# A change to a kernel

A Trainium2 kernel in raw Bass. Each change is traced through the code before it is run; then its result is given, and at the end why.

## The inputs

From the reference program:

~~~python
D_MODEL = 1024
BATCH = 1
SEQ = 512
DEPTH = 2
CTX_LEN = 256
GRID_W = 64
HEAD_DIM = 64
ROPE_BASE = 10000.0
EPS = 1e-6
NEG_INF = -1e30
GDN_HEADS = D_MODEL // 128
GDN_DIM = 64
GDN_CHUNK = 64
SHORT_CONV = 3
DIFF_HEADS = D_MODEL // 256
DIFF_DIM = 64
DIFF_VDIM = 2 * DIFF_DIM
Q_BLOCK = 128
SWA_HEADS = D_MODEL // 128
SWA_KV_HEADS = 2
SWA_GROUP = SWA_HEADS // SWA_KV_HEADS
SWA_WINDOW = 128
SWA_BLOCK = 128
HY_CH = D_MODEL // 2
HY_ORDER = 2
HY_BANDS = 16
HY_EMB = 1 + 2 * HY_BANDS
HY_HID = 64
HY_MIN_DECAY = math.log(1e-2) / 1.5
HY_MAX_DECAY = math.log(1e-2) / 0.3
D_FF = ((8 * D_MODEL // 3 + 127) // 128) * 128
FFN_CONV = 3
N_MOD = 6
AB_SPLITS = (3 * GDN_HEADS * GDN_DIM, GDN_HEADS * GDN_DIM, 2 * GDN_HEADS, 2 * GDN_HEADS,
             DIFF_HEADS * 2 * DIFF_DIM, DIFF_HEADS * 2 * DIFF_DIM, DIFF_HEADS * DIFF_VDIM)
AB_OUT = GDN_HEADS * GDN_DIM + DIFF_HEADS * DIFF_VDIM
CD_OUT = SWA_HEADS * HEAD_DIM + HY_CH
~~~

The reference program's inputs, by name, type and shape:

~~~text
x: float32 [1, 512, 1024]
c: float32 [1, 1024]
ctx: float32 [1, 256, 1024]
c_ctx: float32 [1024]
w_mod: float32 [2, 1024, 6144]
b_mod: float32 [2, 6144]
norm_g: float32 [2, 4, 1024]
ffn_w_up: float32 [2, 1024, 5632]
ffn_conv: float32 [2, 3, 5632]
ffn_w_down: float32 [2, 2816, 1024]
ab_w_in: float32 [1, 1024, 3616]
ab_w_out: float32 [1, 1024, 1024]
gdn_conv: float32 [1, 3, 1536]
gdn_a_log: float32 [1, 2, 8]
gdn_dt_bias: float32 [1, 2, 8]
gdn_norm_g: float32 [1, 64]
diff_lambda: float32 [1, 4, 64]
diff_norm_g: float32 [1, 128]
cd_w_in: float32 [1, 1024, 2304]
cd_w_out: float32 [1, 1024, 1024]
swa_sink: float32 [1, 8]
hy_conv: float32 [1, 3, 1536]
hy_w1: float32 [1, 33, 64]
hy_b1: float32 [1, 64]
hy_w2: float32 [1, 64, 64]
hy_b2: float32 [1, 64]
hy_w3: float32 [1, 64, 2048]
hy_freq: float32 [1, 2, 64]
hy_bias: float32 [1, 2, 512]
~~~

## The kernel

This version passes the check below. Parts that the changes do not touch are left out, as marked.

~~~python
import math
from contextlib import ExitStack
import numpy as np
import concourse.bass as bass
from concourse import mybir
F32 = mybir.dt.float32
ALU = mybir.AluOpType
ACT = mybir.ActivationFunctionType
AX = mybir.AxisListType
D = 1024
KT = D // 128
N_X, N_Z = 512, 256
N_ALL = N_X + N_Z
TX, TZ = N_X // 128, N_Z // 128
TT = TX + TZ
D_FF = 2816
FT = D_FF // 128
EPS = 1e-6
HEAD = 64
# ... lines 20 to 23 left out
CX, CZ = N_X // CHUNK, N_Z // CHUNK
# ... lines 25 to 64 left out
    both = lambda a: np.tile(a, (2, 1))
    two = lambda fwd, bwd: both(np.concatenate([fwd, bwd], axis=1))
# ... lines 67 to 102 left out
class Core:
    def __init__(self, nc, a, ctx):
        self.nc, self.a, self.ctx = nc, a, ctx
        self.at = 0
        self.mem = ctx.enter_context(nc.sbuf_tensor("mem", [128, 53200], F32))
        self.ps = ctx.enter_context(nc.psum_tensor("banks", [128, 8, 512], F32))
# ... lines 109 to 117 left out
        self.stat = self.room(256)
# ... lines 119 to 138 left out
    def issue(self, sp, stage, freed, ahead=RING, earlier=None):
        lo, hi = self.range_of[stage]
        for n in range(self.issued, min(hi + ahead, len(self.loads))):
            if n - RING >= lo:
                sp.wait_ge(*freed(n - RING - lo))
            elif earlier:
# ... lines 145 to 166 left out
    def link(ins):
        count[0] += 1
        ins.then_inc(sem, 1)
        eng.wait_ge(sem, count[0])
# ... lines 171 to 179 left out
    def sem(name):
        c.spent.append(c.nc.alloc_semaphore(f"{name}_{n}"))
        return c.spent[-1]
# ... lines 183 to 197 left out
class Modulation:
    LOADS = 6 * 4
    def __init__(self, c, l):
        self.c, self.l = c, l
        o = c.arena_size - 3072
        self.mod, self.bias = c.arena[:, o:o + 1536], c.arena[:, o + 1536:o + 3072]
        self.gain = c.small[:, 0:512]
        self.weights = c.arena[:, o - 2048:o].rearrange("p (k n) -> p k n", k=2)
    def load_biases(self, eng, came):
        a, l = self.c.a, self.l
        for g in range(4):
            for r in range(2):
                p = slice(32 * g + r, 32 * g + r + 1)
                eng.dma_start(self.bias[p, :].rearrange("p (i n) -> p i n", i=6),
                              a["b_mod"][l:l + 1, :].rearrange("a (i g n) -> a i g n", i=6, g=4)[:, :, g, :])\
                    .then_inc(came, 16)
    def load_gains(self, eng, came):
        a, l = self.c.a, self.l
        for g in range(4):
            for r in range(2):
                p = slice(32 * g + r, 32 * g + r + 1)
# ... lines 219 to 231 left out
    def drain(self, i, bank):
        c = self.c
        for g in range(4):
            p = slice(32 * g, 32 * g + 2)
            last = c.nc.vector.tensor_tensor(self.mod[p, 256 * i:256 * i + 256], c.ps[p, bank, 0:256],
                                             self.bias[p, 256 * i:256 * i + 256], ALU.add)
# ... lines 238 to 248 left out
        both = chunks(w)
# ... lines 250 to 267 left out
def project_features(c, name, n_tiles, dst, kind, z=N_Z, taps=None, cols=256, ahead=RING):
    nc = c.nc
    st, sem = stage(c)
    lo, _ = c.range_of[name]
    ht = ht_view(c)
    per = cols // 128
# ... lines 274 to 278 left out
    with st, nc.Block() as block:
        product, drained, done, last_out = sem("product"), sem("drained"), sem("done"), sem("last_out")
        rotated, dve_chain = sem("rotated"), sem("dve_chain")
# ... lines 282 to 312 left out
        def _(act):
# ... lines 314 to 316 left out
            for n in range(n_tiles):
                act.wait_ge(product, n + 1)
                px, pz = c.ps[:, 2 * (n % slots), :], c.ps[:, 2 * (n % slots) + 1, 0:z]
                if kind == "rope":
                    if n >= 2:
                        act.wait_ge(done, n - 1)
                    nc.scalar.activation(raw[:, n % 2, :], px, ACT.Copy).then_inc(drained, 1)
                elif conv:
                    nc.scalar.activation(dst[:, n, 0:N_X], px, ACT.Identity, scale=taps(1, n)).then_inc(drained, 1)
                else:
                    nc.scalar.activation(dst[:, n, 0:N_X], px, ACT.Silu if kind == "silu" else ACT.Copy)\
                        .then_inc(drained, 1)
                if z:
                    if conv:
                        nc.scalar.activation(dst[:, n, N_X:N_X + z], pz, ACT.Identity,
                                             scale=taps(1, n)).then_inc(drained, 1)
                    else:
                        nc.scalar.activation(dst[:, n, N_X:N_X + z], pz, ACT.Silu if kind == "silu" else ACT.Copy)\
# ... lines 335 to 340 left out
        def _(dve):
            link = chain(dve, dve_chain)
            for n in range(n_tiles):
# ... lines 344 to 346 left out
                    dve.wait_ge(rotated, n + 1)
                    link(nc.vector.tensor_tensor(turned_sin[:, n % 2, :], c.ps[:, 6 + n % 2, :], c.tab["sin"], ALU.mult))
                    nc.vector.tensor_tensor(dst[:, n, 0:N_X], turned_cos[:, n % 2, :], turned_sin[:, n % 2, :],
                                            ALU.add).then_inc(done, 1)
                elif conv:
                    dve.wait_ge(drained, per_tile * (n + 1))
                    convolve(c, link, dst[:, n, :], c.ps[:, 2 * (n % slots), :], c.ps[:, 2 * (n % slots) + 1, :], z,
                             lambda t: taps(t, n)).then_inc(done, 1)
def convolve(c, link, y, px, pz, z, tap):
    v = c.nc.vector
    parts = [(y[:, 0:N_X], px, N_X)] + ([(y[:, N_X:N_X + z], pz, z)] if z else [])
    for out, src, n in parts:
        step = v.scalar_tensor_tensor(out[:, 1:n], src[:, 0:n - 1], tap(0), out[:, 1:n], ALU.mult, ALU.add)
        if n == parts[-1][2]:
            link(step)
    for out, src, n in parts:
        step = v.scalar_tensor_tensor(out[:, 0:n - 1], src[:, 1:n], tap(2), out[:, 0:n - 1], ALU.mult, ALU.add)
    return step
def outc(c):
    return c.arena[:, 0:KT * N_ALL].rearrange("p (k t) -> p k t", k=KT)
def diff_buffers(c):
    o = KT * N_ALL
    qk = c.arena[:, o:o + 8 * N_ALL].rearrange("p (k t) -> p k t", k=8)
    v = c.arena[:, o + 8 * N_ALL:o + 8 * N_ALL + TT * 512].rearrange("p (t e) -> p t e", t=TT)
    return qk, v, o + 8 * N_ALL + TT * 512
def diff_attention(c):
    nc = c.nc
    st, sem = stage(c)
    qk, v, o = diff_buffers(c)
    out = outc(c)
    prob = c.arena[:, o:o + 6 * N_ALL].rearrange("p (b s m) -> p b s m", b=3, s=2)
    o += 6 * N_ALL
# ... lines 379 to 385 stand in the diff
    n_units = len(units)
# ... lines 387 to 396 stand in the diff
        def keys(u):
# ... lines 398 to 413 stand in the diff
                    pe.wait_ge(turned_sb, u)
                for m in keys(u):
                    last = nc.tensor.transpose(turn[:, m * 128:(m + 1) * 128],
                                               prob[:, u % 3, 0, m * 128:(m + 1) * 128], c.tab["ident"])
                last.then_inc(turned_ps, 1)
            def values(u):
                pe.wait_ge(turned_sb, u + 1)
                if u >= 2:
# ... lines 422 to 437 stand in the diff
                pe.wait_ge(normed, h + 1)
                if h >= 2:
                    pe.wait_ge(written, h - 1)
                for t in range(TT):
                    last = nc.tensor.transpose(flat[:, (h % 2) * 1024 + t * 128:(h % 2) * 1024 + (t + 1) * 128],
                                               by_unit[:, h * TT + t, :], c.tab["ident"])
                last.then_inc(back, 1)
        @block.scalar
        def _(act):
            link = chain(act, act_chain)
            def exps(u, s):
                first = units[u][2]
# ... lines 450 to 461 stand in the diff
                    if u >= 2:
                        act.wait_ge(valued, u - 1)
# ... lines 464 to 480 stand in the diff
                                     scale=c.stat[:, 204:205]).then_inc(written, 1)
        @block.vector
        def _(dve):
# ... lines 484 to 513 stand in the diff
                                        .to_broadcast([128, TT, 128]), ALU.mult).then_inc(normed, 1)
def gdn_buffers(c):
    o = KT * N_ALL
    qkv = c.arena[:, o:o + 12 * N_ALL].rearrange("p (k t) -> p k t", k=12)
    gate = c.arena[:, o + 12 * N_ALL:o + 16 * N_ALL].rearrange("p (k t) -> p k t", k=4)
    return qkv, gate, o + 16 * N_ALL
SMALL = ("g", "beta", "gc", "exp_gc", "exp_tail", "exp_last", "beta_exp_gc", "work")
def small(c, name):
    i = SMALL.index(name)
    return c.small[:, 96 * i:96 * i + 96]
def chunk_of(step, direction):
    if step < CZ:
        return N_X + CHUNK * (step if direction == 0 else CZ - 1 - step)
    return CHUNK * (step - CZ if direction == 0 else CX - 1 - (step - CZ))
def head_norm(c, buf, tiles, n_sum, extra, finish, sq, root):
    nc = c.nc
    st, sem = stage(c)
    sq, root = (ap.rearrange("p (b t) -> p b t", t=N_ALL) for ap in (sq, root))
    flat = c.ps.rearrange("p b n -> p (b n)")
    with st, nc.Block() as block:
        squared, summed, logged, rooted, dve_chain = \
            (sem(n) for n in ("squared", "summed", "logged", "rooted", "dve_chain"))
        @block.tensor
        def _(pe):
            for n in range(len(tiles)):
                pe.wait_ge(squared, n + 1)
                if n >= 4:
                    pe.wait_ge(logged, n - 3)
                s = (n % 4) * 2
                nc.tensor.matmul(c.ps[:, s, :], c.tab["heads"], sq[:, n % 2, 0:N_X], start=True, stop=True)
                nc.tensor.matmul(c.ps[:, s + 1, 0:N_Z], c.tab["heads"], sq[:, n % 2, N_X:N_ALL],
                                 start=True, stop=True).then_inc(summed, 1)
        @block.scalar
        def _(act):
            def square(n):
                if n < len(tiles):
                    if n >= 2:
                        act.wait_ge(summed, n - 1)
                    nc.scalar.activation(sq[:, n % 2, :], buf[:, tiles[n], :], ACT.Square).then_inc(squared, 1)
            square(0)
            for n in range(len(tiles)):
                square(n + 1)
                act.wait_ge(summed, n + 1)
                nc.scalar.activation(root[:, n, :], flat[:, (n % 4) * 1024:(n % 4) * 1024 + N_ALL],
                                     ACT.Ln, bias=EPS, scale=1.0 / n_sum).then_inc(logged, 1)
            for n in range(len(tiles)):
                act.wait_ge(logged, n + 1)
                nc.scalar.activation(root[:, n, :], root[:, n, :], ACT.Exp, bias=extra(n),
                                     scale=-0.5).then_inc(rooted, 1)
        @block.vector
        def _(dve):
            link = chain(dve, dve_chain)
            for n in range(len(tiles)):
                dve.wait_ge(rooted, n + 1)
# ... lines 568 to 579 left out
def chunk_products(c):
    nc = c.nc
    st, sem = stage(c)
# ... lines 583 to 585 left out
    bank = lambda g, what: c.ps[:, 4 * (g % 2) + what, :]
    groups = N_ALL // 128
    q_and_k = qkv.rearrange("p (u k) t -> p k u t", u=3)[:, :, 0:2]
    def place(copy, g, what, cross):
        for chunk in range(2):
            hh = 1 - chunk if cross else chunk
            t = slice(128 * g + 64 * chunk, 128 * g + 64 * chunk + 64)
            src = bank(g, what)[64 * chunk:64 * chunk + 64, :].rearrange("p (v h e) -> p v h e", v=4, h=2)[:, :, hh]
            last = copy((k_rows, v)[what][64 * hh:64 * hh + 64, :, t], src)
        return last
    with st, nc.Block() as block:
        turned, multiplied, dve_drained, act_drained = (sem(n) for n in ("turned", "multiplied", "dve_drained", "act_drained"))
        @block.tensor
        def _(pe):
            for g in range(groups):
# ... lines 601 to 606 left out
                last.then_inc(turned, 1)
                for half in range(2):
                    t = slice(128 * g + 64 * half, 128 * g + 64 * half + 64)
                    for p in range(4):
                        for hh in range(2):
                            pa = slice(64 * hh, 64 * hh + 64)
# ... lines 613 to 617 left out
        def _(act):
            for g in range(groups):
                act.wait_ge(turned, g + 1)
                copy = lambda dst, src: nc.scalar.activation(dst, src, ACT.Copy)
                place(copy, g, 0, False)
                place(copy, g, 1, False).then_inc(act_drained, 1)
        @block.vector
        def _(dve):
            for g in range(groups):
                dve.wait_ge(act_drained, g + 1)
                place(nc.vector.tensor_copy, g, 0, True)
                place(nc.vector.tensor_copy, g, 1, True)
                dve.wait_ge(multiplied, g + 1)
                for half in range(2):
                    t = slice(128 * g + 64 * half, 128 * g + 64 * half + 64)
# ... lines 633 to 638 left out
class DeltaBuffers:
    def __init__(self, c):
        qkv, _, o = gdn_buffers(c)
        x, z = (ap.rearrange("p t d -> p (t d)") for ap in (c.x, c.z))
        cut = lambda ap, at: [ap[:, i:i + 512] for i in range(at, ap.shape[1] - 511, 512)]
        pool = cut(c.arena, o + 4 * N_ALL) + cut(c.ring, 4 * N_ALL) + [c.tab["cos"], c.tab["sin"]] + idle_tables(c)
        pool += cut(x, 0) + cut(z, 0)
        take = lambda n: [pool.pop() for _ in range(n)]
        self.q, self.k, self.v = (qkv[:, 4 * i:4 * i + 4, :] for i in range(3))
        self.kd, self.Y, self.S, self.T, self.X, self.D = (take(2) for _ in range(6))
        self.A, self.E, self.qd = (take(4) for _ in range(3))
        self.g_tri, self.kept, self.r, self.k_tail = take(4)
        self.v_new = self.r
def delta_rule(c):
    nc = c.nc
    st, sem = stage(c)
# ... lines 655 to 668 left out
    halves = (slice(0, 64), slice(64, 128))
    NL = len(LEVELS)
    PE_STEPS, DVE_STEPS = 2 + 2 * NL, 2 + 3 * NL
    first = lambda s: s < CZ // 2 or CZ <= s < CZ + CX // 2
    GR, LEVEL, REC, OUT = 0, (1, 2), (3, 4), 5
    blocks = [(p, pa, slice(64 * p, 64 * p + 64)) for p in range(4) for pa in halves]
    both = [(pa, slice(64 * n, 64 * n + 64)) for n in range(8) for pa in halves]
    pair = lambda b: (2 * b, 2 * b + 1) if 0 <= b < STEPS // 2 else None
    with st, nc.Block() as block:
# ... lines 678 to 681 left out
        qk_ready, inverse, out_ps, out_added = (sem(n) for n in ("qk_ready", "inverse", "out_ps", "out_added"))
        level_ps, level_sb, less_eye, of_four = ([sem(f"{n}{i}") for i in range(2)]
                                                 for n in ("level_ps", "level_sb", "less_eye", "of_four"))
        state, v_ready, kept = (sem(n) for n in ("state", "v_ready", "kept"))
# ... lines 686 to 688 left out
        def _(pe):
# ... lines 690 to 696 left out
            def products(i, lhs, rhs):
                for pa, fr in both:
                    last = mm(c.ps[pa, LEVEL[i], fr], lhs[pa, fr], rhs[pa, fr], start=True, stop=True)
                last.then_inc(level_ps[i], 1)
            def square(s):
                pe.wait_ge(level_sb[s % 2], DVE_STEPS * (s // 2) + 1)
                products(s % 2, m.X[s % 2], m.T[s % 2])
# ... lines 704 to 710 left out
            def correction(s, n):
                pe.wait_ge(level_sb[s % 2], DVE_STEPS * (s // 2) + 4 + 3 * n)
                products(s % 2, m.X[s % 2], m.T[s % 2])
# ... lines 714 to 721 left out
            def new_values(s):
                pe.wait_ge(inverse, s + 1)
# ... lines 724 to 801 left out
        def _(act):
            f = nc.scalar.activation
            def row_decay(s):
# ... lines 805 to 807 left out
                f(m.qd[s % 4], c.ps[:, GR, :], ACT.Exp).then_inc(decays_q, 1)
            def decay(s):
                f(m.E[s % 4], m.E[s % 4], ACT.Abs).then_inc(abs_done, 1)
                act.wait_ge(abs_done, s + 1)
                f(m.E[s % 4], m.E[s % 4], ACT.Exp, scale=-1.0).then_inc(decays, 1)
            def inverse_of_four(s):
                act.wait_ge(level_ps[s % 2], PE_STEPS * (s // 2) + 2)
                f(m.D[s % 2], c.ps[:, LEVEL[s % 2], :], ACT.Copy).then_inc(of_four[s % 2], 1)
            def values(s):
                for r in range(2):
                    act.wait_ge(v_ps[r], s + 1)
                f(m.v_new.rearrange("p (u n) -> p u n", u=2), c.ps[:, REC[0]:REC[1] + 1, 0:256], ACT.Copy).then_inc(v_ready, 1)
            def keep_output(s):
                if first(s):
                    act.wait_ge(out_ps, s + 1)
                    for r in range(2):
                        last = f(chunk(out, s, r), pairs(half(c.ps[:, OUT, :], r)), ACT.Copy)
                    last.then_inc(out_added, 1)
            for b in range(-2, STEPS // 2):
                now, ahead, later = pair(b), pair(b + 1), pair(b + 2)
                if now:
                    values(now[0])
# ... lines 830 to 837 left out
                if now:
                    values(now[1])
# ... lines 840 to 844 left out
        def _(pool):
# ... lines 846 to 856 left out
            def below_four(s):
# ... lines 858 to 860 left out
                tt(four(m.X[s % 2]), four(m.A[s % 4]), mask(0), ALU.mult).then_inc(n_ready, 1)
            def from_eye(s):
                pool.wait_ge(n_ready, s + 1)
                if s >= 2:
                    pool.wait_ge(inverse, s - 1)
                tt(eight(m.D[s % 2]), eye, eight(m.X[s % 2]), ALU.subtract).then_inc(less_eye[s % 2], 1)
# ... lines 867 to 883 left out
            def scale_inverse(s):
# ... lines 885 to 888 left out
                tt(eight(m.Y[s % 2]), eight(m.D[s % 2]), rows("beta", s), ALU.mult).then_inc(inverse, 1)
# ... lines 890 to 894 left out
            def keep_state(s):
                pool.wait_ge(state, s + 1)
                tt(eight(m.kept), eight(m.S[s % 2]), rows("exp_last", s), ALU.mult).then_inc(kept, 1)
# ... lines 898 to 930 left out
        def _(dve):
# ... lines 932 to 941 left out
            def turn_four(s):
                dve.wait_ge(n_ready, s + 1)
                v.transpose(m.T[s % 2], m.X[s % 2]).then_inc(level_sb[s % 2], 1)
# ... lines 945 to 947 left out
            def turn_inverse_of_four(s):
                dve.wait_ge(of_four[s % 2], s // 2 + 1)
                v.transpose(m.X[s % 2], m.D[s % 2]).then_inc(level_sb[s % 2], 1)
# ... lines 951 to 957 left out
            def turn(s, n):
                dve.wait_ge(level_sb[s % 2], DVE_STEPS * (s // 2) + 5 + 3 * n)
                v.transpose(m.X[s % 2], m.D[s % 2]).then_inc(level_sb[s % 2], 1)
# ... lines 961 to 965 left out
            def states(s):
                for r in range(2):
                    dve.wait_ge(state_ps[r], s + 1)
                dve.wait_ge(kept, s + 1)
# ... lines 970 to 972 left out
                v.tensor_tensor(by_bank(m.S[(s + 1) % 2]), by_bank(m.kept), c.ps[:, REC[0]:REC[1] + 1, 0:256],
# ... lines 974 to 1045 left out
    st, sem = stage(c)
# ... lines 1047 to 1068 left out
def mix_and_up(c, l, z, name, src):
    nc, a = c.nc, c.a
    st, sem = stage(c)
    tiles = list(range(TT if z else TX))
    last_pair = len(tiles) - 2
    units = [(j, t) for p in tiles[::2] for j in range(4) for t in (p, p + 1)]
# ... lines 1075 to 1083 left out
    junk, wide_junk = c.arena[:, o + 4 * D:o + 4 * D + 256], c.small[:, 0:D]
    rstd, norm_rstd = c.stat[:, 0:TT], c.stat[:, 16:16 + TT]
    squares = branch_squares(c, 4)
    early, late = ((0, N_X), (N_X, N_ALL)) if z else ((0, 256), (256, N_X))
    with st, nc.Block() as block:
        product, act_out, dve_out, squared = (sem(n) for n in ("product", "act_out", "dve_out", "squared"))
        summed, rooted, scaled_branch, added = (sem(n) for n in ("summed", "rooted", "scaled_branch", "added"))
        norm_rooted, scaled, turned, act_norm, dve_norm = (sem(n) for n in ("norm_rooted", "scaled", "turned",
                                                                          "act_norm", "dve_norm"))
        act_chain, up_product, drained, convolved, gated, done, dve_chain = \
            (sem(n) for n in ("act_chain", "up_product", "drained", "convolved", "gated", "done", "dve_chain"))
# ... lines 1095 to 1099 left out
        def _(pe):
# ... lines 1101 to 1110 left out
            def turn(i):
# ... lines 1112 to 1118 left out
                last.then_inc(turned, 1)
# ... lines 1120 to 1167 left out
        def _(act):
            f = nc.scalar.activation
            square_link, link = chain(act, squared), chain(act, act_chain)
            def keep(n):
                j, t = units[n]
                act.wait_ge(product, n + 1)
                if t >= 4:
                    act.wait_ge(turned, t - 3)
                f(y[:, t % 4, 256 * j:256 * j + 256], c.ps[:, unit_banks[n % 4], 0:256], ACT.Copy).then_inc(act_out, 1)
# ... lines 1177 to 1180 left out
            def branch_root(i):
                act.wait_ge(summed, i + 1)
                f(rstd[:, i:i + 1], rstd[:, i:i + 1], ACT.Sqrt, bias=EPS, scale=1.0 / D).then_inc(rooted, 1)
            def norm_root(i):
                act.wait_ge(added, i + 1)
                link(f(wide_junk, token_tile(c, i), ACT.Square, accum_out=norm_squares(c)[:, i:i + 1]))
                f(norm_rstd[:, i:i + 1], norm_squares(c)[:, i:i + 1], ACT.Sqrt, bias=EPS, scale=1.0 / D).then_inc(norm_rooted, 1)
            def modulate(i):
                act.wait_ge(turned, i + 1)
# ... lines 1190 to 1210 left out
            for n in range(FT):
                for half in range(2):
# ... lines 1213 to 1217 left out
                    f(dst[:, 0:N_X], c.ps[:, bank, :], ACT.Identity, scale=middle_tap(n, half)).then_inc(drained, 1)
                    if z:
                        f(dst[:, N_X:n_all], c.ps[:, bank + 1, 0:z], ACT.Identity,
                          scale=middle_tap(n, half)).then_inc(drained, 1)
# ... lines 1222 to 1225 left out
        def _(dve):
# ... lines 1227 to 1229 left out
            def keep(n):
                j, t = units[n]
                dve.wait_ge(product, n + 1)
                if t >= 4:
                    dve.wait_ge(turned, t - 3)
                v.tensor_copy(y[:, t % 4, 256 * j:256 * j + 256], c.ps[:, unit_banks[n % 4], 0:256]).then_inc(dve_out, 1)
            def sum_squares(i):
                dve.wait_ge(squared, per_pair * (i // 2) + 7 + i % 2)
                v.reduce_sum(rstd[:, i:i + 1], squares[:, i, :], AX.X).then_inc(summed, 1)
            def add(i):
                dve.wait_ge(rooted, i + 1)
# ... lines 1241 to 1245 left out
            def scale(i):
# ... lines 1247 to 1249 left out
            def modulate(i):
                dve.wait_ge(turned, i + 1)
# ... lines 1252 to 1288 left out
class Spread:
    def __init__(self, c, l, sem):
        self.c, self.l, self.m = c, l, Modulation(c, l)
        self.turned, self.columns, self.gate_rows, self.gate, self.gates_dve, self.gates_act = (
            sem(n) for n in ("columns_turned", "columns", "gate_rows", "gate", "gates_dve", "gates_act"))
    def turn_columns(self, half, banks):
# ... lines 1295 to 1302 left out
        last.then_inc(self.turned, 1)
    def keep_columns(self, dve, half, banks):
        c = self.c
        v = c.nc.vector
        dve.wait_ge(self.turned, half + 1)
# ... lines 1308 to 1348 left out
class RowChain:
    def __init__(self, c, sem, n_chunks, ht=None, y=None):
# ... lines 1351 to 1353 left out
        self.rstd, self.norm_rstd = c.stat[:, 0:TT], c.stat[:, 16:16 + TT]
        self.junk = c.small[:, 512:512 + 128]
        names = ("squared", "summed", "rooted", "inverted", "gated", "added", "norm_squared", "norm_rooted", "norm_inverted",
                 "scaled", "turned", "act_norm", "dve_norm")
        (self.squared, self.summed, self.rooted, self.inverted, self.gated, self.added, self.norm_squared, self.norm_rooted,
         self.norm_inverted, self.scaled, self.turned, self.act_norm, self.dve_norm) = (sem(n) for n in names)
    def sum_squares(self, dve, i, squared):
        dve.wait_ge(self.squared, squared)
        self.c.nc.vector.reduce_sum(self.rstd[:, i:i + 1], self.squares[:, i, :], AX.X).then_inc(self.summed, 1)
    def branch_root(self, act, i):
        act.wait_ge(self.summed, i + 1)
        self.c.nc.scalar.activation(self.rstd[:, i:i + 1], self.rstd[:, i:i + 1], ACT.Sqrt, bias=EPS,
                                    scale=1.0 / D).then_inc(self.rooted, 1)
    def add(self, dve, i):
        c, y = self.c, self.y
        v = c.nc.vector
        dve.wait_ge(self.rooted, i + 1)
        v.reciprocal(self.rstd[:, i:i + 1], self.rstd[:, i:i + 1]).then_inc(self.inverted, 1)
# ... lines 1372 to 1376 left out
    def norm_root(self, act, i, ready=None):
        c = self.c
        act.wait_ge(*(ready or (self.added, i + 1)))
        c.nc.scalar.activation(self.y[:, i, :], token_tile(c, i), ACT.Square,
                               accum_out=norm_squares(c)[:, i:i + 1]).then_inc(self.norm_squared, 1)
        act.wait_ge(self.norm_squared, i + 1)
        c.nc.scalar.activation(self.norm_rstd[:, i:i + 1], norm_squares(c)[:, i:i + 1], ACT.Sqrt, bias=EPS,
                               scale=1.0 / D).then_inc(self.norm_rooted, 1)
    def scale(self, dve, i):
        v = self.c.nc.vector
        dve.wait_ge(self.norm_rooted, i + 1)
        v.reciprocal(self.norm_rstd[:, i:i + 1], self.norm_rstd[:, i:i + 1]).then_inc(self.norm_inverted, 1)
# ... lines 1389 to 1391 left out
    def turn(self, pe, i, banks, depth=1):
# ... lines 1393 to 1400 left out
        last.then_inc(self.turned, 1)
    def modulate_act(self, act, i, banks):
        c = self.c
        act.wait_ge(self.turned, i + 1)
# ... lines 1405 to 1409 left out
    def modulate_dve(self, dve, i, banks):
        c = self.c
        dve.wait_ge(self.turned, i + 1)
# ... lines 1413 to 1418 left out
class Down:
    CHUNKS, BANKS = 8, 4
    def __init__(self, c, l, groups, sem, rows, side=None):
        self.c, self.rows, self.side = c, rows, side
        self.lo = c.range_of[f"down{l}"][0]
        self.units = [(u, j, t) for u, group in enumerate(groups) for j in range(self.CHUNKS) for t in group]
# ... lines 1425 to 1458 left out
    def keep_act(self, act, n):
        _, j, t = self.units[n]
        act.wait_ge(self.product, n + 1)
        self.c.nc.scalar.activation(self.rows.y[:, t, 128 * j:128 * j + 128], self.c.ps[:, n % self.n_banks, 0:128],
                                    ACT.Copy).then_inc(self.act_out, 1)
# ... lines 1464 to 1474 left out
    def square(self, act, n):
# ... lines 1476 to 1479 left out
        self.c.nc.scalar.activation(self.rows.junk, self.rows.y[:, t, 128 * j:128 * j + 128], ACT.Square,
                                    accum_out=self.rows.squares[:, t, j:j + 1]).then_inc(self.rows.squared, 1)
class Features:
    def __init__(self, c, name, n_tiles, dst, kind, sem, banks, z=0, taps=None, cols=256, work=None, turn_banks=(6, 7)):
        self.c, self.name, self.n_tiles, self.dst, self.kind, self.z, self.taps = c, name, n_tiles, dst, kind, z, taps
        self.turn_banks = turn_banks
        self.lo, self.per, self.banks, self.cols = c.range_of[name][0], cols // 128, banks, cols
        self.per_tile = 2 if z else 1
        names = ("product", "drained", "done", "rotated", "chain")
        self.product, self.drained, self.done, self.rotated, self.dve_chain = (sem(f"{name}_{n}") for n in names)
# ... lines 1490 to 1527 left out
    def scalar(self, act, between=None):
        c = self.c
        f = c.nc.scalar.activation
        for n in range(self.n_tiles):
            act.wait_ge(self.product, n + 1)
            px, pz = c.ps[:, self.bank(n)[0], :], c.ps[:, self.bank(n)[-1], 0:self.z]
            if self.kind == "rope":
                if n >= 2:
                    act.wait_ge(self.done, n - 1)
                f(self.raw[:, n % 2, :], px, ACT.Copy).then_inc(self.drained, 1)
                if self.z:
                    f(self.dst[:, n, N_X:N_X + self.z], pz, ACT.Copy).then_inc(self.drained, 1)
            else:
                f(self.dst[:, n, 0:N_X], px, ACT.Identity, scale=self.taps(1, n)).then_inc(self.drained, 1)
# ... lines 1542 to 1546 left out
        link = chain(dve, self.dve_chain)
# ... lines 1548 to 1560 left out
def down_and_project(c):
    nc, a = c.nc, c.a
    st, sem = stage(c)
# ... lines 1564 to 1575 left out
    with st, nc.Block() as block:
# ... lines 1577 to 1638 left out
        def _(act):
# ... lines 1640 to 1674 left out
            for t in range(0, TT, 2):
                act.wait_ge(v_product, t + 1)
                nc.scalar.activation(v_[:, t, :], c.ps[:, (0, 2, 4, 5)[t % 4], 0:128], ACT.Copy).then_inc(v_act, 1)
# ... lines 1678 to 1721 left out
def down_and_store(c):
    nc = c.nc
    st, sem = stage(c)
    rows = RowChain(c, sem, Down.CHUNKS)
    down = Down(c, 1, [(0, 1), (2, 3)], sem, rows)
    n_units, half = len(down.units), len(down.units) // 2
# ... lines 1728 to 1767 left out
class GdnGates:
# ... lines 1769 to 1775 left out
        self.came, self.product, self.sums, self.act_step, self.dve_step, self.rates_in = (sem(n) for n in names)
# ... lines 1777 to 1864 left out
    def exps(self, eng):
        c, f = self.c, self.c.nc.scalar.activation
        eng.wait_ge(self.dve_step, 14)
        self.act(eng, f(small(c, "exp_gc"), small(c, "gc"), ACT.Exp))
        self.act(eng, f(small(c, "exp_last"), small(c, "exp_last"), ACT.Exp))
        self.act(eng, f(small(c, "exp_tail"), small(c, "exp_tail"), ACT.Exp))
# ... lines 1871 to 1874 left out
class Lambda:
    def __init__(self, c, sem):
# ... lines 1877 to 1880 left out
        self.came, self.step, self.exped = sem("lambda_in"), sem("lambda_step"), sem("lambda_exped")
    def load(self, eng):
        c = self.c
        eng.dma_start(self.rows, c.a["diff_lambda"][0].partition_broadcast(128)).then_inc(self.came, 16)
        eng.dma_start(c.stat[:, 204:205], c.a["diff_norm_g"][0].unsqueeze(1)).then_inc(self.came, 16)
    def dot(self, eng):
# ... lines 1887 to 1890 left out
        v.tensor_reduce(self.dots, self.prod, AX.X, ALU.add).then_inc(self.step, 1)
    def exp(self, eng):
        eng.wait_ge(self.step, 2)
        self.c.nc.scalar.activation(self.dots, self.dots, ACT.Exp).then_inc(self.exped, 1)
    def join(self, eng):
        c, v = self.c, self.c.nc.vector
        eng.wait_ge(self.exped, 1)
        v.tensor_tensor(c.stat[:, 203:204], self.dots[:, 1:2], self.dots[:, 0:1], ALU.subtract).then_inc(self.step, 1)
# ... lines 1899 to 1901 left out
def first_block(c):
    nc, a = c.nc, c.a
    st, sem = stage(c)
    ht = ht_view(c)
    out = outc(c).rearrange("p k t -> p (k t)")
    qk, v_, _ = diff_buffers(c)
# ... lines 1908 to 1924 left out
    lam = Lambda(c, sem)
# ... lines 1926 to 1928 left out
    with st, nc.Block() as block:
        ident_in, table_in, rows_in, cond = sem("ident_in"), sem("table_in"), sem("rows_in"), sem("cond")
        x_in = [sem(f"x_in_{t}") for t in range(TT)]
        rows_turned, columns = sem("rows_turned"), sem("row_columns")
# ... lines 1933 to 1940 left out
        diff_qk = Features(c, "diff_qk", 8, qk, "rope", sem, [(0, 1), (2, 3)], z=N_Z, work=out[:, 0:3072], turn_banks=(6, 6))
# ... lines 1942 to 2025 left out
        def _(act):
# ... lines 2027 to 2045 left out
            for n, (j, t) in enumerate(v_units):
                if n % 2 == 0:
                    act.wait_ge(v_product, n + 1)
                    nc.scalar.activation(v_[:, t, 256 * j:256 * j + 256], c.ps[:, n % 4, 0:256], ACT.Copy).then_inc(v_act, 1)
# ... lines 2050 to 2113 left out
def cd_buffers(c):
    at = [KT * N_ALL]
# ... lines 2116 to 2125 left out
    prob = take(3 * 640).rearrange("p (b m) -> p b m", b=3)
    turned = take(4 * 640).rearrange("p (b m) -> p b m", b=4)
    return out, q, k, k2, v, prob, turned, u, work
def window_attention(c):
    nc, a = c.nc, c.a
    st, sem = stage(c)
    out, q_, k_, k2, v_, prob, turned, _, _ = cd_buffers(c)
    top, neg, total, sink_exp = (c.stat[:, 2 * i:2 * i + 2] for i in range(4))
    sink, neg_sink = c.stat[:, 16:24], c.stat[:, 24:32]
    units = [(q, h) for q in range(TX) for h in range(8)]
    n_units = len(units)
    scale = HEAD ** -0.5
    flat = c.ps.rearrange("p b n -> p (b n)")
    score = lambda u: flat[:, (u % 2) * 1024:(u % 2) * 1024 + 640]
    turn = flat[:, 2048:2048 + 640]
    window = lambda q: range(max(0, q - 1), min(TX, q + 2))
    tiles = lambda q: [TX, TX + 1] + list(window(q))
    with st, nc.Block() as block:
        names = ("sink_in", "ready", "scored", "maxed", "exped", "sink_exped", "weighed", "turned_ps", "turned_sb",
                 "valued", "written", "dve_chain")
        sink_in, ready, scored, maxed, exped, sink_exped, weighed, turned_ps, turned_sb, valued, written, dve_chain = \
# ... lines 2147 to 2151 left out
        def _(pe):
            pe.wait_ge(ready, 1)
            for i in range(n_units + 4):
                if i < n_units:
                    q, h = units[i]
                    if i >= 2:
                        pe.wait_ge(exped, i - 1)
                    pa = slice(64 * (h % 2), 64 * (h % 2) + 64)
                    lhs, keys, s = q_[pa, h // 2, q * 128:(q + 1) * 128], k2[pa, h // 4, :], score(i)
                    w = window(q)
                    first = w[0] * 128
# ... lines 2163 to 2167 left out
                    last.then_inc(scored, 1)
                if 0 <= i - 2 < n_units:
                    u = i - 2
                    q, h = units[u]
                    pe.wait_ge(weighed, u + 1)
                    if u:
                        pe.wait_ge(turned_sb, u)
# ... lines 2175 to 2177 left out
                    last.then_inc(turned_ps, 1)
                if i % 2 == 0 and 0 <= i - 4 < n_units:
                    u = i - 4
                    q, h = units[u]
                    pe.wait_ge(turned_sb, u + 2)
# ... lines 2183 to 2191 left out
                    last.then_inc(valued, 1)
        @block.scalar
        def _(act):
            for i in range(n_units + 2):
                if 0 <= i - 2 < n_units:
                    u = i - 2
                    n = len(tiles(units[u][0])) * 128
                    act.wait_ge(turned_ps, u + 1)
                    if u >= 4:
                        act.wait_ge(valued, u // 2 - 1)
                    nc.scalar.activation(turned[:, u % 4, 0:n], turn[:, 0:n], ACT.Copy).then_inc(turned_sb, 1)
                if i < n_units:
                    q, h = units[i]
                    n = len(tiles(q)) * 128
                    act.wait_ge(maxed, i + 1)
                    if i >= 3:
                        act.wait_ge(turned_ps, i - 2)
                    nc.scalar.activation(prob[:, i % 3, 0:n], score(i)[:, 0:n], ACT.Exp, bias=neg[:, i % 2:i % 2 + 1],
                                         scale=scale, accum_out=total[:, i % 2:i % 2 + 1]).then_inc(exped, 1)
                    nc.scalar.activation(sink_exp[:, i % 2:i % 2 + 1], sink[:, h:h + 1], ACT.Exp,
                                         bias=neg[:, i % 2:i % 2 + 1]).then_inc(sink_exped, 1)
        @block.vector
        def _(dve):
# ... lines 2215 to 2222 left out
            for i in range(n_units + 5):
                if i < n_units:
# ... lines 2225 to 2228 left out
                    dve.wait_ge(scored, i + 1)
# ... lines 2230 to 2236 left out
                    v.tensor_scalar(neg[:, b], top[:, b], -scale, neg_sink[:, h:h + 1], ALU.mult, ALU.min)\
                        .then_inc(maxed, 1)
                if 0 <= i - 1 < n_units:
# ... lines 2240 to 2245 left out
                    v.tensor_scalar(prob[:, u % 3, 0:n], prob[:, u % 3, 0:n], total[:, b], None, ALU.mult)\
                        .then_inc(weighed, 1)
                if i % 2 and 0 <= i - 5 < n_units:
                    u = i - 5
                    q, h = units[u]
                    dve.wait_ge(valued, u // 2 + 1)
# ... lines 2252 to 2254 left out
        at = [KT * N_X]
# ... lines 2256 to 2273 left out
def turn_tiles(c, jobs, copies=()):
    nc = c.nc
    st, sem = stage(c)
    with st, nc.Block() as block:
        turned, act_out, dve_out, copied = sem("turned"), sem("act_out"), sem("dve_out"), sem("copied")
        @block.tensor
        def _(pe):
            for n, (_, blocks) in enumerate(jobs):
# ... lines 2282 to 2285 left out
                last.then_inc(turned, 1)
# ... lines 2287 to 2304 left out
    st, sem = stage(c)
# ... lines 2306 to 2349 left out
def filter_lags(c, hy, order):
    nc = c.nc
    st, sem = stage(c)
    sq = hy.tmp
    with st, nc.Block() as block:
        product, decayed, squared, used, summed, act_chain, combined = \
# ... lines 2356 to 2405 left out
def transform(c, src, hy, values, finish, finish_pool=None, join=None):
    nc = c.nc
    st, sem = stage(c)
    with st, nc.Block() as block:
# ... lines 2410 to 2422 left out
        def _(dve):
            link = chain(dve, chained)
            for f in range(2):
                for s in range(2):
                    dve.wait_ge(product, 2 * f + s + 1)
                    dve.wait_ge(even_out, 2 * f + s + 1)
                    total, mirrored, odd = values(s, 0, f), values(s, 1, f), c.ps[:, 4 * f + 2 * s + 1, :]
# ... lines 2430 to 2454 left out
def inverse(c, hy, by_token, finish):
    nc = c.nc
    st, sem = stage(c)
    with st, nc.Block() as block:
        product, chained = sem("product"), sem("chained")
        @block.tensor
        def _(pe):
            for i in range(4):
                cut = slice(i * 128, (i + 1) * 128)
# ... lines 2464 to 2480 left out
def hyena(c):
# ... lines 2482 to 2486 left out
    def tokens_of(k, t):
        first = 256 * (t % 2) + t // 2
# ... lines 2489 to 2502 left out
        one, part, other = (hy.tmp[:, i, :] for i in (4, 5, 6))
        for mirror, total in enumerate((one, other)):
# ... lines 2505 to 2568 left out
~~~

## The check

Each version is built for the chip and then run in the instruction-level simulator with its race detector on. The run must end, and the outputs must be finite and agree with the reference within bounds. A version can fail by a data race, a semaphore race, a deadlock, NaN or inf, wrong values, a read of memory that it has not written, or a refusal by the build. The simulator fills memory that was never written with NaN and refuses most reads of bytes that still belong to an earlier tile.

## Change 1, to the kernel above

~~~diff
--- before.py
+++ after.py
@@ -379,7 +379,10 @@
     turned = c.arena[:, o:o + 2 * N_ALL].rearrange("p (b m) -> p b m", b=2)
     raw = out[:, 0:4, :]
     by_unit = raw.rearrange("p k t -> p (k t)").rearrange("p (n e) -> p n e", e=128)
-    top, neg, total, lam = (c.stat[:, i * 4:i * 4 + 4].rearrange("p (b s) -> p b s", b=2) for i in range(4))
+    top, neg = (c.stat[:, i * 4:i * 4 + 4].rearrange("p (b s) -> p b s", b=2) for i in range(2))
+    total = c.stat[:, 64:72].rearrange("p (b s) -> p b s", s=2)
+    inverse = c.stat[:, 72:80].rearrange("p (b s) -> p b s", s=2)
+    ratio = c.stat[:, 80:84]
     rstd = c.stat[:, 16:16 + 4 * TT]
     junk = c.small[:, 768:896]
     units = [(q, h, 0) for h in range(4) for q in range(TX)] + [(q, h, N_X) for h in range(4) for q in (TX, TX + 1)]
@@ -387,10 +390,13 @@
     place = lambda u: units[u][1] * TT + units[u][0]
     scale = HEAD ** -0.5
     flat = c.ps.rearrange("p b n -> p (b n)")
-    score = lambda s: flat[:, s * 1024:s * 1024 + N_ALL]
-    turn = flat[:, 2048:2048 + N_ALL]
+    def score(u, s):
+        o = 1536 * (u % 2) + N_ALL * s
+        return flat[:, o:o + N_ALL]
+    turn = flat[:, 3072:3072 + N_ALL]
+    valued_at = lambda u: flat[:, 3840 + 128 * (u % 2):3968 + 128 * (u % 2)]
     with st, nc.Block() as block:
-        scored, maxed, exped, weighed = sem("scored"), sem("maxed"), sem("exped"), sem("weighed")
+        scored, maxed, exped, weighed = [sem("scored_0"), sem("scored_1")], sem("maxed"), sem("exped"), sem("weighed")
         turned_ps, turned_sb, valued, kept = sem("turned_ps"), sem("turned_sb"), sem("valued"), sem("kept")
         rooted, normed, back, written = sem("rooted"), sem("normed"), sem("back"), sem("written")
         dve_chain, act_chain = sem("dve_chain"), sem("act_chain")
@@ -398,16 +404,19 @@
             return range(units[u][2] // 128, TT)
         @block.tensor
         def _(pe):
-            def scores(u, s):
+            def scores(u):
                 q, h, first = units[u]
-                if u:
-                    pe.wait_ge(exped, 2 * (u - 1) + s + 1)
-                r = slice(64 * s, 64 * s + 64)
-                lhs = qk[r, h, q * 128:(q + 1) * 128]
-                if not first:
-                    nc.tensor.matmul(score(s)[:, 0:N_X], lhs, qk[r, 4 + h, 0:N_X], start=True, stop=True)
-                nc.tensor.matmul(score(s)[:, N_X:N_ALL], lhs, qk[r, 4 + h, N_X:N_ALL],
-                                 start=True, stop=True).then_inc(scored, 1)
+                if u >= 2:
+                    pe.wait_ge(exped, 2 * (u - 2) + 2)
+                cut = 1024 - N_ALL
+                parts = [(1, N_X, N_ALL), (0, N_X, N_ALL)] if first else \
+                    [(0, 0, N_X), (1, 0, cut), (1, cut, N_ALL), (0, N_X, N_ALL)]
+                for s, a, b in parts:
+                    r = slice(64 * s, 64 * s + 64)
+                    last = nc.tensor.matmul(score(u, s)[:, a:b], qk[r, h, q * 128:(q + 1) * 128], qk[r, 4 + h, a:b],
+                                            start=True, stop=True)
+                    if b == N_ALL:
+                        last.then_inc(scored[s], 1)
             def turn_unit(u):
                 pe.wait_ge(weighed, u + 1)
                 if u:
@@ -422,16 +431,14 @@
                     pe.wait_ge(kept, u - 1)
                 h = units[u][1]
                 for m in keys(u):
-                    last = nc.tensor.matmul(c.ps[:, 6 + u % 2, 0:128], turned[:, u % 2, m * 128:(m + 1) * 128],
+                    last = nc.tensor.matmul(valued_at(u), turned[:, u % 2, m * 128:(m + 1) * 128],
                                             v[:, m, h * 128:(h + 1) * 128], start=m == keys(u)[0], stop=m == TT - 1)
                 last.then_inc(valued, 1)
             for i in range(n_units + 3):
                 if i < n_units:
-                    scores(i, 0)
+                    scores(i)
                 if 0 <= i - 2 < n_units:
                     turn_unit(i - 2)
-                if i < n_units:
-                    scores(i, 1)
                 if 0 <= i - 3 < n_units:
                     values(i - 3)
             for h in range(4):
@@ -450,12 +457,13 @@
                 act.wait_ge(maxed, 2 * u + s + 1)
                 if u >= 3:
                     act.wait_ge(turned_ps, u - 2)
-                nc.scalar.activation(prob[:, u % 3, s, first:N_ALL], score(s)[:, first:N_ALL], ACT.Exp,
+                nc.scalar.activation(prob[:, u % 3, s, first:N_ALL], score(u, s)[:, first:N_ALL], ACT.Exp,
                                      bias=neg[:, u % 2, s:s + 1], scale=scale,
-                                     accum_out=total[:, u % 2, s:s + 1]).then_inc(exped, 1)
+                                     accum_out=total[:, u % 4, s:s + 1]).then_inc(exped, 1)
             for i in range(n_units + 4):
                 if i < n_units:
                     exps(i, 0)
+                    exps(i, 1)
                 if 0 <= i - 2 < n_units:
                     u = i - 2
                     act.wait_ge(turned_ps, u + 1)
@@ -464,17 +472,15 @@
                     first = units[u][2]
                     nc.scalar.activation(turned[:, u % 2, first:N_ALL], turn[:, first:N_ALL],
                                          ACT.Copy).then_inc(turned_sb, 1)
-                if i < n_units:
-                    exps(i, 1)
                 if 0 <= i - 4 < n_units:
                     u = i - 4
                     act.wait_ge(valued, u + 1)
-                    nc.scalar.activation(by_unit[:, place(u), :], c.ps[:, 6 + u % 2, 0:128], ACT.Copy).then_inc(kept, 1)
+                    nc.scalar.activation(by_unit[:, place(u), :], valued_at(u), ACT.Copy,
+                                         scale=inverse[:, u % 4, 0:1]).then_inc(kept, 1)
                     act.wait_ge(kept, u + 1)
                     link(nc.scalar.activation(junk, by_unit[:, place(u), :], ACT.Square,
                                               accum_out=rstd[:, place(u):place(u) + 1]))
-            link(nc.scalar.activation(rstd, rstd, ACT.Ln, bias=EPS, scale=1.0 / 128))
-            nc.scalar.activation(rstd, rstd, ACT.Exp, scale=-0.5).then_inc(rooted, 1)
+            nc.scalar.activation(rstd, rstd, ACT.Sqrt, bias=EPS, scale=1.0 / 128).then_inc(rooted, 1)
             for h in range(4):
                 act.wait_ge(back, h + 1)
                 nc.scalar.activation(out[:, 4 + h, :], flat[:, (h % 2) * 1024:(h % 2) * 1024 + N_ALL], ACT.Copy,
@@ -484,30 +490,31 @@
             link = chain(dve, dve_chain)
             def maxima(u, s):
                 first = units[u][2]
-                dve.wait_ge(scored, 2 * u + s + 1)
-                link(nc.vector.reduce_max(top[:, u % 2, s:s + 1], score(s)[:, first:N_ALL], AX.X))
+                dve.wait_ge(scored[s], u + 1)
+                link(nc.vector.reduce_max(top[:, u % 2, s:s + 1], score(u, s)[:, first:N_ALL], AX.X))
                 if u >= 2:
                     dve.wait_ge(exped, 2 * u - 2)
                 nc.vector.tensor_scalar(neg[:, u % 2, s:s + 1], top[:, u % 2, s:s + 1], -scale, None,
                                         ALU.mult).then_inc(maxed, 1)
             for i in range(n_units + 1):
                 if i < n_units:
-                    maxima(i, 0)
+                    for s in range(2):
+                        maxima(i, s)
                 if i:
                     u = i - 1
                     first = units[u][2]
-                    b = u % 2
+                    b = u % 4
                     dve.wait_ge(exped, 2 * u + 2)
-                    link(nc.vector.reciprocal(total[:, b, :], total[:, b, :]))
-                    link(nc.vector.tensor_tensor(lam[:, b, 1:2], total[:, b, 1:2], c.stat[:, 203:204], ALU.mult))
-                    link(nc.vector.tensor_scalar(prob[:, u % 3, 1, first:N_ALL], prob[:, u % 3, 1, first:N_ALL],
-                                                 lam[:, b, 1:2], None, ALU.mult))
-                    nc.vector.scalar_tensor_tensor(prob[:, u % 3, 0, first:N_ALL], prob[:, u % 3, 0, first:N_ALL],
-                                                   total[:, b, 0:1], prob[:, u % 3, 1, first:N_ALL],
+                    if u >= 4:
+                        dve.wait_ge(kept, u - 3)
+                    link(nc.vector.reciprocal(inverse[:, b, :], total[:, b, :]))
+                    link(nc.vector.scalar_tensor_tensor(ratio[:, b:b + 1], inverse[:, b, 1:2], c.stat[:, 203:204],
+                                                        total[:, b, 0:1], ALU.mult, ALU.mult))
+                    nc.vector.scalar_tensor_tensor(prob[:, u % 3, 0, first:N_ALL], prob[:, u % 3, 1, first:N_ALL],
+                                                   ratio[:, b:b + 1], prob[:, u % 3, 0, first:N_ALL],
                                                    ALU.mult, ALU.add).then_inc(weighed, 1)
-                if i < n_units:
-                    maxima(i, 1)
             dve.wait_ge(rooted, 1)
+            link(nc.vector.reciprocal(rstd, rstd))
             for h in range(4):
                 units_of = by_unit[:, h * TT:(h + 1) * TT, :]
                 nc.vector.tensor_tensor(units_of, units_of, rstd[:, h * TT:(h + 1) * TT].unsqueeze(2)
~~~

### Trace

1. Hunks in order.
   - Hunk 1: `top, neg` stay at stat 0..7. `total` moves to stat 64..71 (4 slots × 2), `inverse` is new at 72..79, and `ratio` is new at 80..83.
   - Hunk 2: `score(u, s)` sits at PSUM float 1536·(u%2)+768·s, `turn` at 3072..3839, and `valued_at(u)` at 3840+128·(u%2). `scored` becomes two semaphores.
   - Hunk 3: `scores(u)` issues both halves in ordered parts under one `exped` wait.
   - Hunk 4: `values` writes `valued_at(u)`, and the loop has one score call.
   - Hunks 5 and 6: both `exps` run first, `accum_out` goes to `total[u % 4]`, the keep copy scales by `inverse`, and Ln/Exp becomes Sqrt.
   - Hunk 7: both maxima run first, the weights become `ratio`, a `kept` wait is added, and a final reciprocal of `rstd` is added.

2. Do the score matmuls stay inside one bank? A bank holds 512 floats, and `cut` is 1024-768=256.
   - u=0: (0,0,512) is floats 0..511, bank 0. (1,0,256) is 768..1023, bank 1. (1,256,768) is 1024..1535, bank 2. (0,512,768) is 512..767, bank 1.
   - u=1 adds 1536, so it uses banks 3, 4, 5.
   - Units with `first`=512 write 1280..1535 (bank 2) and 512..767 (bank 1).
   
   Each part is a complete start/stop group, so clearing bits in shared bank 1 destroys no data. The split is legal.

3. Are scores overwritten early? `scores(u)` waits `exped >= 2*(u-2)+2`. For u=2 that is 2, both exps of unit 0. Those exps follow `maxed`, hence the maxima reads. For u=23 it is 44, which is units 0..21. The rewritten bank triple is free. Unit u-1 is in the other triple.

4. Can DVE read bank 1 while PE still writes it? `maxima(u,0)` waits `scored[0] >= u+1`. That increment is on the last issued part, (0,512,768). The Trainium skill's TensorE page states that matmuls complete in program order, so all parts have landed. `maxima(u,1)` follows on DVE. That write-against-read conflict is closed.

5. Who reads bank 1 after that? `maxima(u,0)` increments `maxed` to 2u+1, and `exps(u,0)` waits exactly `2*u+s+1`. ACT then reads score(u,0), floats 0..767 for u=0, banks 0 and 1. DVE meanwhile goes on to `maxima(u,1)`, reading 768..1535, banks 1 and 2. Its only wait before that read is `scored[1] >= u+1`, already met. Nothing orders this read with the ACT read. All 128 partitions are involved. The Trainium skill's PSUM page says two engines on one bank and quadrant collide even when both read and the columns are disjoint. For u≥16 the ACT read is 512..767 and the DVE read 1280..1535, banks 1 and 2, so only the first sixteen units are exposed.

6. Bank 7 next. `turn` covers 3072..3839: m=0..3 in bank 6, m=4,5 in bank 7 at 3584..3839. Both `valued_at` slots, 3840..3967 and 3968..4095, are in bank 7. Does clearing bits by `start` break an accumulation? PE runs all of `values(u)` consecutively, with no transpose inside the group, so sums stay right.

7. Does anything order `values` writes with the ACT read of `turn`? Take i=5.
   - PE: `turn_unit(3)` ends with `turned_ps`=4. PE then runs `values(2)`, which waits `turned_sb >= 3`, the ACT copy of unit 2, and `kept >= 1`. Neither names the copy of unit 3.
   - ACT at i=5: after both exps it waits `turned_ps >= 4` and copies `turn[:, first:N_ALL]` of unit 3, reading 3584..3839 in bank 7.
   - `values(2)` writes 3840..3967 in bank 7.
   
   The bytes are disjoint but the bank and partitions are the same, with no path between the write and the read. The same holds at every i from 3 to 25, including units with first=512, which read exactly 3584..3839.

8. Is the other direction ordered? ACT at i=5 increments `turned_sb` to 4 after copying unit 3, then reads `valued_at(1)` at 3968..4095. PE at i=6 enters `turn_unit(4)`, which waits `weighed >= 5` and `turned_sb >= 4`. Both can be met while ACT is still in its keep copy. The transposes m=4,5 write 3584..3839 in bank 7. Here too nothing orders the pair: `kept` is awaited only in `values`, which comes after. The removed layout had `turn` in banks 4 and 5 and values in banks 6 and 7, so this contact is new.

9. Deadlock? DVE weighing of u waits `kept >= u-3`. For u=4 that is kept of unit 0, done by ACT at i=4 after `exps(4)`, whose maxima DVE issued in its iteration 4, before weighing unit 4 in iteration 5. For u=23, kept of unit 19 occurs at ACT i=23. PE at i needs exps of i-2, weighed i-2, copied i-3 and kept i-5; all come from earlier work. The loops progress.

10. Small buffers.
    - `total[u%4]` is rewritten by ACT at u after `turned_ps >= u-2`, which follows weighing of u-3 and hence u-4's reads.
    - `inverse[u%4]` is rewritten only after `kept >= u-3`, so ACT has read unit u-4.
    - ACT's read of `inverse` for u follows `valued >= u+1`, which descends from `weighed`, itself after the linked reciprocal.
    - `prob` slot u%3 is guarded by `turned_ps >= u-2`.
    
    No byte race appears. Other holders of stat 64..83 are partly in omitted lines, and stages are separate blocks in the printed code.

11. Arithmetic: (p0 + λ·t0/t1·p1)/t0 equals p0/t0 + λ·p1/t1, and scaling the token partition by `inverse[:, u%4, 0:1]` is valid after the value product. Sqrt then reciprocal equals the former power -0.5; `link` covers the reciprocal before the multiply. `scalar_tensor_tensor` with one pointer scalar and SBUF operands is legal on DVE.

12. Weighing: values, slots and progress hold, but three bank contacts have no ordering. The strongest is step 7, a TensorE write against a ScalarE read in bank 7 on each middle trip. Step 5 can come earlier, at unit 0, but is read against read. The forecast is a PSUM bank conflict reported as a data race; the doubt is whether the detector treats disjoint columns of a bank as conflicting.

Verdict before the run: it fails with a data race (chance of passing: 30 in 100).

### Result

The version failed with a data race.

~~~text
PsumBankConflict: PSUM bank conflict (core 0): PE WRITE(banks) and the earlier PE WRITE(banks) both use PSUM bank 1, partitions 0-31, and nothing orders them: the earlier instruction is PE instruction #577 and engine PE is only synchronized with PE instructions through #575. PSUM collision: two Tensor Engine matmuls from different row tiles (stationary operands at SBUF partitions 64 and 0, tiling mode 64x128) write the same PSUM bank quadrant (partitions 0-127 and 0-127) without ordering. The PE array runs different row tiles of one tiling mode concurrently; on trn2 this is NRT error 1004 (PSUM_COLLISION) at 4 or more fp32 columns per matmul and silently wrong sums at 1-2 columns.
Prior Instruction I-1265 :  PE Matmult out=[dt.float32@banks_set+768:[[4096, 128], [1, 256]]] in=[dt.float32@mem_set+3444353:[[53200, 64], [1, 256]], dt.float32@mem_set+3441281:[[53200, 64], [1, 128]]] start_tensor_calc=True stop_tensor_calc=True tile_size=(64, 128) tile_position=(64, 0) 
Current Instruction I-1267 :  PE Matmult out=[dt.float32@banks_set+512:[[4096, 128], [1, 256]]] in=[dt.float32@mem_set+40065:[[53200, 64], [1, 256]], dt.float32@mem_set+36481:[[53200, 64], [1, 128]]] start_tensor_calc=True stop_tensor_calc=True tile_size=(64, 128) tile_position=(0, 0)  update:S[scored_0_2]++1
~~~

## Trying a fix

The message sets I-1265 (stationary partition 64, floats 768..1023) against I-1267 (partition 0, floats 512..767). In `scores(0)` these are parts `(1, 0, cut)` and `(0, N_X, N_ALL)`. The new offset `N_ALL * s` in `score` puts both in bank 1. Step 4's completion order does not separate row tiles of 64 rows, and PE waits for nothing between #577 and the last part. That part must wait on `scored[1]`; six score banks leave none for padding. The same bank-sharing remains in steps 5, 7 and 8: `exps` must follow both maxima, and bank 7 needs `values(u)` after the copy of `turn_unit(u + 1)` and the keep of u-1. The latter also orders the next transposes.

~~~diff
--- before.py
+++ after.py
@@ -413,4 +413,6 @@
                     [(0, 0, N_X), (1, 0, cut), (1, cut, N_ALL), (0, N_X, N_ALL)]
                 for s, a, b in parts:
+                    if s == 0 and a == N_X:
+                        pe.wait_ge(scored[1], u + 1)
                     r = slice(64 * s, 64 * s + 64)
                     last = nc.tensor.matmul(score(u, s)[:, a:b], qk[r, h, q * 128:(q + 1) * 128], qk[r, 4 + h, a:b],
@@ -427,7 +429,7 @@
                 last.then_inc(turned_ps, 1)
             def values(u):
-                pe.wait_ge(turned_sb, u + 1)
-                if u >= 2:
-                    pe.wait_ge(kept, u - 1)
+                pe.wait_ge(turned_sb, min(u + 2, n_units))
+                if u:
+                    pe.wait_ge(kept, u)
                 h = units[u][1]
                 for m in keys(u):
@@ -455,5 +457,5 @@
             def exps(u, s):
                 first = units[u][2]
-                act.wait_ge(maxed, 2 * u + s + 1)
+                act.wait_ge(maxed, 2 * u + 2)
                 if u >= 3:
                     act.wait_ge(turned_ps, u - 2)
~~~

The wait on `scored[1]` separates the row tiles in bank 1, `maxed` at 2u+2 separates the DVE and ACT reads, and the waits in `values` leave bank 7 one engine at a time. Deadlock is the new risk: the copy of u+1 and the keep of u-1 fall in ACT trip u+3 and need only PE work issued before `values(u)`, so it should progress. Left-out users of stat 64..83 remain the doubt. Chance of passing: 80 in 100.

The patched version passed the check.

The run confirms that the patched version passes; it was not run on a chip. The `scored[1]` wait cures the reported fault. It is needed only while `first` is 0: units at `N_X` put the two parts in different banks. The `maxed` and `values` hunks also order steps 5, 7 and 8, but neither was tested alone. They give up the overlap of `exps(u, 0)` with `maxima(u, 1)` and of `values(u)` with the copy of u+1 and the keep of u-1.

## Why change 1 failed

The Trainium skill's PSUM page decides the case: different row tiles may not write one bank at the same time, and software has to order them. The removed layout gave s=0 banks 0 and 1 and s=1 banks 2 and 3, so the two row tiles shared none. The fault is real on a chip wherever the two writes overlap in time: the page reports the collision at 4 or more fp32 columns per matmul.

The trace in hindsight. The outcome was reached by a wrong cause: steps 5, 7 and 8 named other pairs, and step 12 ranked step 7 first.

Step 2 is false in "The split is legal." It put both parts in bank 1 but tested only the clearing of bits, not the row tiles at partitions 0 and 64. Step 12's "three bank contacts have no ordering" omits this one, and also `values(u)` writing bank 7 while the keep of u-1 may read it.

Steps 5, 7 and 8 hold against the code, but no run reported them. The patched version orders them: `exps` waits `2 * u + 2`, and `values` waits `min(u + 2, n_units)` on `turned_sb` and `u` on `kept`. Step 8's "`kept` is awaited only in `values`" is true of PE's own waits alone: the weighing waits for it too, and `turn_unit(4)` inherits that through `weighed`, but it covers unit 0 and not the keep of unit 1, so the step's conclusion stands.

Step 12's doubt about disjoint columns is settled for two TensorE writes from different row tiles, not for step 5's two reads, nor for the TensorE write against a ScalarE read of steps 7 and 8.

To carry over. When a change repacks PSUM so that matmuls from different row tiles of one tiling mode, here with stationary operands at SBUF partitions 0 and 64, write the same quadrant of one bank, check for a completion wait or an explicit drain between the two writes, besides checking bank limits and cleared bits.
